# A change to a kernel

A Trainium2 kernel in raw Bass. Each change is traced through the code before it is run; then its result is given, and at the end why.

## The inputs

From the reference program:

~~~python
D_MODEL = 1024
BATCH = 1
SEQ = 2048
DEPTH = 1
HEAD_DIM = 64
MIX_WIDTH = D_MODEL
A_WIDTH = MIX_WIDTH // 4
A_HEADS = A_WIDTH // HEAD_DIM
CHUNK = 128
B_WIDTH = MIX_WIDTH // 2
B_HEADS = B_WIDTH // HEAD_DIM
B_KV_HEADS = B_HEADS // 4
KV_WIDTH = B_KV_HEADS * HEAD_DIM
WINDOW = 128
BLOCK = WINDOW
N_BUCKETS = 32
MAX_DISTANCE = 128
C_WIDTH = MIX_WIDTH - A_WIDTH - B_WIDTH
CONV_WIDTH = 31
IN_WIDTH = 2 * A_WIDTH + B_WIDTH + 2 * KV_WIDTH + 2 * C_WIDTH
N_EXPERTS = 32
N_GROUPS = 4
EXPERTS_PER_GROUP = N_EXPERTS // N_GROUPS
TOP_K = 2
D_EXPERT = D_MODEL // 2
MOE_BLOCK = 128
ALPHA = (2 * DEPTH) ** 0.25
BETA = (8 * DEPTH) ** -0.25
LN_EPS = 1e-5
ADA_SCALE = 0.2
NEG_INF = -1e30
kernel_name = 'hybrid_gmlp_swa_conformer_grouped_moe_encoder'
_drawn_inputs = setup_inputs
def setup_inputs(seed: int = 0) -> dict:
    key = jax.random.key(seed)
    ks = iter(jax.random.split(key, 40))
    def nrm(shape, s=1.0):
        return s * jax.random.normal(next(ks), shape, jnp.float32)
    L = DEPTH
    return {
        'x': nrm((BATCH, SEQ, D_MODEL)),
        'c': nrm((BATCH, D_MODEL)),
        'ada_w': nrm((L, D_MODEL, 6 * D_MODEL), ADA_SCALE * D_MODEL ** -0.5),
        'ada_b': nrm((L, 6 * D_MODEL), 0.02),
        'w_in': nrm((L, D_MODEL, IN_WIDTH), D_MODEL ** -0.5),
        'b_in': nrm((L, IN_WIDTH), 0.02),
        'gmlp_ln_g': 1.0 + nrm((L, A_WIDTH), 0.02),
        'gmlp_ln_b': nrm((L, A_WIDTH), 0.02),
        'gmlp_ws': nrm((L, A_HEADS, CHUNK, CHUNK), CHUNK ** -0.5),
        'gmlp_bs': 1.0 + nrm((L, A_HEADS, CHUNK), 0.02),
        'attn_sink': nrm((L, B_HEADS), 0.5),
        'conv_w': nrm((L, CONV_WIDTH, C_WIDTH), CONV_WIDTH ** -0.5),
        'conv_b': nrm((L, C_WIDTH), 0.02),
        'conv_ln_g': 1.0 + nrm((L, C_WIDTH), 0.02),
        'conv_ln_b': nrm((L, C_WIDTH), 0.02),
        'w_out': nrm((L, MIX_WIDTH, D_MODEL), BETA * MIX_WIDTH ** -0.5),
        'b_out': nrm((L, D_MODEL), 0.02),
        'ln_mix_g': 1.0 + nrm((L, D_MODEL), 0.02),
        'ln_mix_b': nrm((L, D_MODEL), 0.02),
        'w_gate': nrm((L, N_EXPERTS, D_MODEL, D_EXPERT), D_MODEL ** -0.5),
        'w_up': nrm((L, N_EXPERTS, D_MODEL, D_EXPERT), D_MODEL ** -0.5),
        'w_down': nrm((L, N_EXPERTS, D_EXPERT, D_MODEL), BETA * D_EXPERT ** -0.5),
        'ln_ffn_g': 1.0 + nrm((L, D_MODEL), 0.02),
        'ln_ffn_b': nrm((L, D_MODEL), 0.02),
        'rel_bias': nrm((N_BUCKETS, B_HEADS), 0.5),
        'router_w': nrm((D_MODEL, N_EXPERTS), D_MODEL ** -0.5),
        'router_bias': nrm((N_EXPERTS,), 0.01),
    }
def setup_inputs(seed=0):
    import zlib
    import numpy as np
    out = dict(_drawn_inputs(seed))
    spreads = {}
    factors = {'gmlp_ln_g': 3.631,
     'gmlp_ln_b': 4.599,
     'gmlp_bs': 3.406,
     'attn_sink': 8.0,
     'conv_ln_g': 3.731,
     'conv_ln_b': 6.593,
     'ln_ffn_g': 2.827,
     'ln_ffn_b': 2.91}
    for name, (base, spread) in spreads.items():
        noise = np.random.default_rng([zlib.crc32(name.encode()), seed]).standard_normal(out[name].shape)
        drawn = base * np.exp(spread * noise) if base else spread * noise
        out[name] = __import__('jax').numpy.asarray(drawn.astype(out[name].dtype))
    for name, factor in factors.items():
        out[name] = (out[name] * factor).astype(out[name].dtype)
    return out
~~~

## The kernel

This version passes the check below. Parts that the changes do not touch are left out, as marked.

~~~python
import math
from contextlib import ExitStack
import numpy as np
import concourse.bass as bass
from concourse import mybir
ALU = mybir.AluOpType
ACT = mybir.ActivationFunctionType
AX = mybir.AxisListType
F32 = mybir.dt.float32
F32R = mybir.dt.float32r
I32 = mybir.dt.int32
P = 128
D = 1024
SEQ = 2048
TILES = SEQ // P
DC = D // P
HD = 64
A_W, A_HEADS = 256, 4
B_W, B_HEADS, KV_HEADS = 512, 8, 2
C_W, TAPS = 256, 31
HALO = TAPS // 2
CC = C_W // P
# ... lines 23 to 29 left out
N_BUCKETS, MAX_DISTANCE = 32, 128
# ... lines 31 to 36 left out
HALF = 512
ROWS = 32
# ... lines 39 to 50 left out
GU_SLOTS, DOWN_SLOTS = 3, 2
GU_BY_ACT, GU_BY_DVE = (1, 3, 5, 7), (0, 2, 4, 6)
# ... lines 53 to 59 stand in the diff
                  ("group_tie", GROUPS * GROUPS), ("e_plus_1", E), ("e_from_32", E), ("block_starts", SLOTS - 1),
                  ("minus_half", 1), ("masked", 1), ("list_column", 2), ("gu_slot_steps", E), ("eps", 1),
# ... lines 62 to 100 left out
    half, exact = N_BUCKETS // 2, N_BUCKETS // 4
# ... lines 102 to 114 left out
    def one(self):
        self.n += 1
        return 1
# ... lines 118 to 126 left out
    if any(not isinstance(value, int) for _, value in waits):
        engine.wait_ge(*met)
    for sem, value in waits:
# ... lines 130 to 132 left out
GATE, VALUE, SGU_V, SGU_U, KEY, VAL, QUERY = range(7)
CHUNK_KINDS = ((GATE, VALUE), (GATE, VALUE), (SGU_V, SGU_V), (SGU_U, SGU_U), (KEY, VAL), (QUERY, QUERY),
               (QUERY, QUERY))
CHUNK_PAIRS = len(CHUNK_KINDS)
CHUNKS = 2 * CHUNK_PAIRS
PER_HALF = 4 * CHUNK_PAIRS
UNITS = 2 * PER_HALF
MACROS = SEQ // HALF
QPAIRS = B_HEADS // 2
EDGE = 32
SPAN = SEQ // 2
CONV_FIRST = (0, SPAN - EDGE // 2)
CONV_COUNT = (SPAN - EDGE // 2, SPAN + EDGE // 2)
LN_WINDOWS = (((0, 512), (512, 496)), ((0, 352), (352, 344), (696, 344)))
# ... lines 147 to 153 stand in the diff
    h, r = divmod(n, PER_HALF)
    return h, r // 4, r % 4 // 2, r % 2
# ... lines 156 to 161 stand in the diff
EMPTIED_BY_DVE = (VALUE, KEY, QUERY)
QUERY_CHUNKS = slice(2 * 5, 2 * 7)
MINUS_SCALE = -HD ** -0.5
def project_tokens(nc, io, keep):
    with ExitStack() as ctx:
        def sb(name, shape, dt=F32):
            return ctx.enter_context(nc.sbuf_tensor(name, shape, dt))
        def sem(name):
            keep["done_semaphores"].append(nc.alloc_semaphore(name=name))
            return keep["done_semaphores"][-1]
        const = keep["const"]
        C = {k: const[:, a:b] for k, (a, b) in CONST.items()}
        ident = C["identity"]
        k_all, v_all, carry = keep["k_all"], keep["v_all"], keep["carry"]
        x_raw = keep["x_raw"]
        x_hi = [sb(f"x_hi_{m}", [P, DC, HALF], F32R) for m in range(2)]
        x_lo = [sb(f"x_lo_{m}", [P, DC, HALF], F32R) for m in range(2)]
        w_raw = [sb(f"w_raw_{i}", [P, DC, P]) for i in range(2)]
        w_hi = [sb(f"w_hi_{i}", [P, DC, P], F32R) for i in range(2)]
        w_lo = [sb(f"w_lo_{i}", [P, DC, P], F32R) for i in range(2)]
        sig = sb("sig", [P, 2, HALF])
        y_win = sb("y_win", [P, CC, EDGE + SPAN + EDGE // 2])
        conv = sb("conv", [P, CC, SPAN + EDGE // 2])
        gelu_v, gelu_u = sb("gelu_v", [P, 2, HALF]), sb("gelu_u", [P, 2, HALF])
# ... lines 186 to 189 left out
        tmp = sb("sgu_tmp", [P, 2, HALF])
        std = sb("conv_std", [P, SPAN + EDGE // 2])
        v_stat = sb("v_stat", [P, 4, 6])
        v_mean = sb("v_mean", [P, 4, 2])
        v_var, v_rstd = sb("v_var", [P, 4]), sb("v_rstd", [P, 4])
# ... lines 195 to 201 stand in the diff
        g_bs = sb("g_bs_rows", [P, A_HEADS, P])
        g_gain = sb("g_gain", [P, 2])
        g_shift = sb("g_shift", [P, A_W])
        g_bias = sb("g_bias", [P, 2, P])
        cw = sb("cw", [P, CC, TAPS + 3])
# ... lines 207 to 213 stand in the diff
                    conv[:, :, :].rearrange("p a b -> p (a b)")[:, 0:2 * D]]
        wo_stage = [x[:, :, :].rearrange("p a b -> p (a b)") for x in (gelu_v, v_nat)]
        wo_stage_hi = gelu_u[:, :, :].rearrange("p a b -> p (a b)")
        gain1 = tmp[:, :, :].rearrange("p a b -> p (a b)")
        ada_late = [x_raw[:, 4 * i:4 * i + 4, :].rearrange("p a b -> p (a b)") for i in range(2)]
        banks = [ctx.enter_context(nc.psum_tensor(f"proj_bank{b}", [P, HALF], F32)) for b in range(8)]
# ... lines 220 to 227 stand in the diff
            sem("late_used"), sem("rows_read"), sem("rows_ready"), sem("rows_stored"))
        toe_filled, toe_ready, toe_stored, toe_spread = (
# ... lines 230 to 234 left out
        bias_filled, bias_ready = sem("bias_filled"), sem("bias_ready")
        x_landed = [sem(f"x_landed_{i}") for i in range(4)]
        x_mod_act, x_mod_dve, x_high, x_low = sem("x_mod_act"), sem("x_mod_dve"), sem("x_high"), sem("x_low")
        w_landed = [sem(f"w_landed_{i}") for i in range(2)]
        w_high, w_low = sem("w_high"), sem("w_low")
        filled, act_emptied, dve_emptied, kq_high = (
# ... lines 241 to 246 left out
        conv_steps, dve_steps = sem("conv_steps"), sem("dve_steps")
# ... lines 248 to 250 left out
        cat_high, cat_low = sem("cat_high"), sem("cat_low")
        cat_stored = [sem(f"cat_stored_{i}") for i in range(2)]
# ... lines 253 to 258 stand in the diff
            h, m = divmod(macro, 2)
            return h * (4 + 2 * len(LN_WINDOWS[0])) + 2 * m + c
# ... lines 261 to 275 left out
        def _(sp):
            sp.dma_start(ada_c[:, :], io["c"]).then_inc(consts_landed, 16)
            sp.dma_start(const[:, :], io["const"]).then_inc(consts_landed, 16)
# ... lines 279 to 288 stand in the diff
                    sp.wait_ge(w_low, c - 1)
                sp.dma_start(w_raw[side][:, :, :].rearrange("p a b -> p (a b)"), io["w_in"][2 * p + side]
                             ).then_inc(w_landed[side], 16)
            def load_x(macro, piece):
                sp.dma_start(x_raw[:, 2 * piece:2 * piece + 2, :].rearrange("p a b -> p (a b)"),
                             io["xT"][macro, :, 2 * HALF * piece:2 * HALF * (piece + 1)]
# ... lines 295 to 301 stand in the diff
            def store_cat(index, dst):
                sp.wait_ge(cat_low, index + 1)
                for hl in range(2):
                    sp.dma_start(dst(hl), cat_stage[:, index % 2, hl, 0:dst(hl).shape[-1]] if len(dst(hl).shape) == 2
                                 else cat_stage[:, index % 2, hl, :].rearrange("p (t c) -> p t c", c=P)
                                 ).then_inc(cat_stored[index % 2], 16)
# ... lines 308 to 322 left out
            def store_q(n):
                h, p, m, side = unit_of(n)
                at = units_up_to(n, (QUERY,)) - 1
                sp.wait_ge(dve_emptied, units_up_to(n, EMPTIED_BY_DVE))
                for hl in range(2):
# ... lines 328 to 340 stand in the diff
                h, p, m, side = unit_of(n)
# ... lines 342 to 357 stand in the diff
                if h == 0 and r == 20:
# ... lines 359 to 365 stand in the diff
                if h == 0 and r == 27:
                    for piece in range(4):
                        sp.wait_ge(x_low, 2 * DC + 2 * (piece + 1))
# ... lines 369 to 372 left out
                if h == 1 and r == 6:
                    sp.wait_ge(toe_spread, 16)
                    sp.wait_ge(x_low, DC * MACROS)
# ... lines 376 to 388 left out
            for slot in range(2):
                sp.wait_ge(cat_stored[slot], 16 * N_STAGED)
                sp.wait_ge(q_stored[slot], 16 * units_up_to(UNITS - 1, (QUERY,)))
            sp.wait_ge(yc_stored, 16 * len(late_cat))
            sp.wait_ge(rows_stored, 32)
# ... lines 394 to 417 stand in the diff
                    else:
                        pe.wait_ge(dve_emptied, units_up_to(n - 3, EMPTIED_BY_DVE))
                pe.wait_ge(w_low, chunk_of(h, p, side) + 1)
                for k in range(DC):
                    if p == 0 and side == 0:
                        pe.wait_ge(x_low, DC * macro + k + 1)
                    mm(bank[:, :], w_hi[side][:, k, :], x_hi[m][:, k, :], start=(k == 0), stop=False)
                    mm(bank[:, :], w_hi[side][:, k, :], x_lo[m][:, k, :], start=False, stop=False)
                    last = mm(bank[:, :], w_lo[side][:, k, :], x_hi[m][:, k, :], start=False, stop=(k == DC - 1))
                last.then_inc(filled, 1)
# ... lines 428 to 435 stand in the diff
                    last = mm(banks[ADA_BANK][32 * q:32 * q + 32, :], ada_silu[:, k:k + 1].to_broadcast([P, 32]),
                              ada_late[i % 2][:, q * HALF:(q + 1) * HALF], start=(k == 0), stop=(k == DC - 1))
                last.then_inc(late_used, 1)
            def transpose_sgu(macro):
                pe.wait_ge(act_emptied, units_up_to(PER_HALF * (macro // 2) + 9 + 2 * (macro % 2), EMPTIED_BY_ACT))
# ... lines 441 to 447 left out
                for i in range(4):
                    for c in range(2):
                        at = (i % 2) * A_W + c * P
                        last = tr(banks[V_BANKS[i // 2]][:, at:at + P], gelu_v[:, c, i * P:(i + 1) * P], ident)
                last.then_inc(vT_filled, 1)
            def mix(macro):
                pe.wait_ge(v_norm_ready, macro + 1)
                if macro > 0:
# ... lines 456 to 462 stand in the diff
                            head = 2 * c + hh
                            last = mm(banks[MIX_BANKS[c]][HD * hh:HD * hh + HD, i * P:(i + 1) * P],
                                      v_nat[:, i, head * HD:(head + 1) * HD], g_ws[:, head, :], start=True, stop=True)
                last.then_inc(mix_filled, 1)
            def transpose_val(macro):
                pe.wait_ge(act_emptied, units_up_to(PER_HALF * (macro // 2) + 17 + 2 * (macro % 2), EMPTIED_BY_ACT))
# ... lines 469 to 488 left out
            def conv_var(h):
                for w in range(len(LN_WINDOWS[h])):
                    n = LN_WINDOWS[h][w][1]
                    pe.wait_ge(sq_ready, windows_before(h, w) + 1)
                    for c in range(CC):
# ... lines 494 to 502 stand in the diff
                    transpose_sgu(2 * h)
# ... lines 504 to 517 left out
        def _(dve):
            tt, ts, stt, copy = (nc.vector.tensor_tensor, nc.vector.tensor_scalar, nc.vector.scalar_tensor_tensor,
                                 nc.vector.tensor_copy)
            steps = Count()
            steps.begin(0)
            def after():
                dve.wait_ge(dve_steps, steps.now())
            def low(out, raw, high):
                return tt(out, raw, high, ALU.subtract)
# ... lines 527 to 551 stand in the diff
                if CHUNK_KINDS[p][side] == QUERY:
                    stt(w_lo[side][:, :, :], w_raw[side][:, :, :], MINUS_SCALE, w_hi[side][:, :, :].bitcast(F32),
# ... lines 554 to 579 stand in the diff
                        done = CC * TAPS * h + TAPS * c + tap
# ... lines 581 to 586 stand in the diff
                        else:
                            dve.wait_ge(conv_steps, done)
                            stt(out, y_source(h, c, tap), cw[:, c, tap:tap + 1], out, ALU.mult, ALU.add
                                ).then_inc(conv_steps, 1)
                        yield tap
            def normalise_sgu(macro):
                dve.wait_ge(vT_filled, macro + 1)
                for i in range(4):
                    bank = banks[V_BANKS[i // 2]]
                    last = nc.vector.bn_stats(v_stat[:, i, :], bank[:, (i % 2) * A_W:(i % 2 + 1) * A_W])
                last.then_inc(dve_steps, steps.one())
# ... lines 598 to 655 left out
            def split_yc(h):
                for w in range(len(LN_WINDOWS[h])):
                    n = LN_WINDOWS[h][w][1]
                    for c in range(CC):
                        index = yc_index(h, w, c)
                        dve.wait_ge(cat_high, index + 1)
                        low(cat_stage[:, index % 2, 1, 0:n].bitcast(F32R), conv[:, c, conv_cols(h, w)],
                            cat_stage[:, index % 2, 0, 0:n]).then_inc(cat_low, 1)
            for h in range(2):
                taps = convolve(h)
# ... lines 666 to 672 stand in the diff
                    chunk = 2 * p + side
                    bias = b_in[:, chunk:chunk + 1]
                    if kind == VALUE:
                        if h == 1 and p == 0 and m == 0:
# ... lines 677 to 683 stand in the diff
                            ).then_inc(dve_emptied, 1)
                    elif kind == KEY:
# ... lines 686 to 695 left out
                    if WO_AT <= n < WO_AT + 2 * WO_ROWS:
                        k, low_part = divmod(n - WO_AT, 2)
                        if low_part:
                            dve.wait_ge(wo_high, k + 1)
                            stage = wo_stage[k % 2]
                            low(stage.bitcast(F32R), stage, wo_stage_hi).then_inc(wo_low, 1)
# ... lines 702 to 709 left out
                    if m == 1 and next_pair(h, p)[0] < 2:
                        split_w(*next_pair(h, p), side)
# ... lines 712 to 719 stand in the diff
                        dve.wait_ge(rows_read, part + 1)
                        rows = slice(0, P // 2) if part == 0 else slice(0, P)
# ... lines 722 to 745 left out
            split_late_yc(2)
# ... lines 747 to 760 stand in the diff
            def split_w(h, p, side):
# ... lines 762 to 791 stand in the diff
                act.wait_ge(val_filled, macro + 1)
                nc.scalar.copy(v_all[:, 4 * macro:4 * macro + 4, :].rearrange("p a b -> p (a b)"),
                               banks[VAL_BANK][:, :]).then_inc(val_emptied, 1)
            def high_ya(macro):
                for c in range(2):
                    index = ya_index(macro, c)
                    act.wait_ge(ya_ready, 2 * macro + c + 1)
                    if index >= 2:
                        act.wait_ge(cat_stored[index % 2], 32 * (index // 2))
                    nc.scalar.copy(cat_stage[:, index % 2, 0, :].bitcast(F32R), gelu_u[:, c, :]).then_inc(cat_high, 1)
# ... lines 802 to 805 left out
            def root(h):
                for w in range(len(LN_WINDOWS[h])):
                    act.wait_ge(var_filled, windows_before(h, w) + 1)
                    af(std[:, conv_cols(h, w)], banks[LN_BANKS[w]][:, 0:LN_WINDOWS[h][w][1]], ACT.Sqrt,
                       bias=C["eps"]).then_inc(std_ready, 1)
# ... lines 811 to 825 left out
            def late_silu(w):
                cols, n, at = conv_cols(1, w), LN_WINDOWS[1][w][1], windows_before(1, w)
                act.wait_ge(norm_ready, at + 1)
                for c in range(CC):
                    last = af(conv[:, c, cols], conv[:, c, cols], ACT.Silu, bias=cw[:, c, TAPS + 2:TAPS + 3],
                              scale=cw[:, c, TAPS + 1:TAPS + 2])
# ... lines 832 to 835 left out
                else:
                    act.wait_ge(vT_filled, MACROS)
                    act.wait_ge(cat_low, N_STAGED)
                    act.wait_ge(dve_emptied, units_up_to(PER_HALF + 7, EMPTIED_BY_DVE))
                act.wait_ge(silu_ready, at + 1)
# ... lines 841 to 843 left out
            for n in range(UNITS):
                h, p, m, side = unit_of(n)
                r = n % PER_HALF
                if n == UNITS - 2:
                    late_silu(0)
# ... lines 849 to 860 stand in the diff
                        act.wait_ge(vT_filled, macro)
# ... lines 862 to 889 stand in the diff
                    split_w(*next_pair(h, p), side)
                if WO_AT <= n < WO_AT + 2 * WO_ROWS and (n - WO_AT) % 2 == 0:
                    k = (n - WO_AT) // 2
                    act.wait_ge(wo_scaled, k + 1)
                    if k > 0:
# ... lines 895 to 902 stand in the diff
                    for k in range(DC):
                        split_x(2, k)
                if h == 0 and r == 27:
                    for k in range(DC):
                        modulate(3, k)
                        act.wait_ge(x_mod_act, BEFORE_X2 + DC + k + 1)
# ... lines 909 to 952 left out
        def sb(name, shape, dt=F32):
            return ctx.enter_context(nc.sbuf_tensor(name, shape, dt))
        def sem(name):
            return ctx.enter_context(nc.semaphore(name))
        const = keep["const"]
        C = {k: const[:, a:b] for k, (a, b) in CONST.items()}
        ident = C["identity"]
# ... lines 960 to 1009 left out
        S = [ctx.enter_context(nc.psum_tensor(f"psum_scores{g}", [P, HALF], F32)) for g in range(2)]
# ... lines 1011 to 1021 left out
        x_landed = [sem(f"x_tile_landed_{i}") for i in range(2)]
# ... lines 1023 to 1278 left out
            def low(out, raw, high):
                return tt(out, raw, high, ALU.subtract)
# ... lines 1281 to 1339 left out
            def modulate(t):
                dve.wait_ge(xn_ready, t + 1)
                if t > 0:
                    dve.wait_ge(h2_stored, 16 * t)
                    dve.wait_ge(h2T_filled, 2 * t)
                tt(h2[:, :], xn[:, :], h2_gain[:, :], ALU.mult).then_inc(h2_steps, 1)
                dve.wait_ge(h2_steps, t + 1)
                tt(h2[:, :], h2[:, :], h2_shift[:, :], ALU.add).then_inc(h2_ready, 1)
# ... lines 1348 to 1392 left out
                def after():
                    dve.wait_ge(router_steps, n.now())
# ... lines 1395 to 1501 left out
                def after():
                    dve.wait_ge(table_steps, made.now())
# ... lines 1504 to 1737 left out
        def sb(name, shape, dt=F32):
            return ctx.enter_context(nc.sbuf_tensor(name, shape, dt))
# ... lines 1740 to 1749 left out
        def sb(name, shape, dt=F32):
            return ctx.enter_context(nc.sbuf_tensor(name, shape, dt))
        def sem(name):
            return ctx.enter_context(nc.semaphore(name))
        const = keep["const"]
        C = {k: const[:, a:b] for k, (a, b) in CONST.items()}
        ident = C["identity"]
# ... lines 1757 to 1761 left out
        xT = sb("xT", [P, DC, ROWS])
# ... lines 1763 to 1803 left out
        def blocks(engine, but=0):
# ... lines 1805 to 2142 left out
def build(nc, io):
    with ExitStack() as ctx:
# ... lines 2145 to 2157 left out
        with ExitStack() as mixing:
            keep["k_all"] = mixing.enter_context(nc.sbuf_tensor("k_all", [P, 2, SEQ], F32R))
            keep["v_all"] = mixing.enter_context(nc.sbuf_tensor("v_all", [P, TILES, KV_W], F32))
            keep["x_raw"] = mixing.enter_context(nc.sbuf_tensor("x_raw", [P, DC, HALF], F32))
            keep["q_tile"] = mixing.enter_context(nc.sbuf_tensor("q_tile", [P, 2, QPAIRS, 2, P], F32R))
            keep["band_landed"] = mixing.enter_context(nc.semaphore("band_landed"))
            keep["q_landed"] = [mixing.enter_context(nc.semaphore(f"q_landed_{i}")) for i in range(2)]
# ... lines 2165 to 2167 left out
def kernel(**inputs):
# ... lines 2169 to 2195 left out
    arrays = {
        "const": const,
        "onehot": onehot,
# ... lines 2199 to 2206 stand in the diff
        "b_in": columns(a["b_in"][0][in_order]),
        "g_gain": columns(a["gmlp_ln_g"][0]),
# ... lines 2209 to 2228 left out
    io = {k: nc.dram_tensor(f"in_{k}", v.shape, mybir.dt.from_np(v.dtype), kind="ExternalInput").ap()
          for k, v in arrays.items()}
# ... lines 2231 to 2233 left out
    io["h2"] = nc.dram_tensor("h2_kept", (TILES + PAD_TILES, P, D), F32, kind="Internal").ap()
# ... lines 2235 to 2250 left out
~~~

## The check

Each version is built for the chip and then run in the instruction-level simulator with its race detector on. The run must end, and the outputs must be finite and agree with the reference within bounds. A version can fail by a data race, a semaphore race, a deadlock, NaN or inf, wrong values, a read of memory that it has not written, or a refusal by the build. The simulator fills memory that was never written with NaN and refuses most reads of bytes that still belong to an earlier tile.

## Change 1, to the kernel above

~~~diff
--- before.py
+++ after.py
@@ -53,7 +53,8 @@
 DOWN_BY_ACT, DOWN_BY_DVE = (1, 3), (0, 2)
 ADA_COLS = 6 * D // P
 ADA_PARTS, ADA_RING = 3, 4
-N_PARAMS = 7
+N_PARAMS = 6
+N_CONSTS = 6
 CONST = {}
 _at = 0
 for _name, _n in (("identity", P), ("ones", P), ("mean_c", P), ("earlier", P), ("expert_tie", E * EPG),
@@ -147,7 +148,9 @@
 LN_BANKS = (7, 4, 5)
 TAPS_AT = {4: 3, 5: 3, 6: 3, 7: 3, 8: 4, 9: 4, 10: 2, 11: 3, 12: 1, 13: 2, 14: 3, 15: 2, 16: 4, 17: 4, 18: 3, 19: 4,
            20: 3, 21: 4, 22: 4, 23: 3}
-ADA_AT = 2
+ADA_AT = 4
+FIRST = (0, 2, 1, 3)
+ADA_AHEAD = 2
 WO_AT = 17
 WO_ROWS = DC + 1
 def unit_of(n):
@@ -156,6 +159,10 @@
 def kind_of(n):
     _, p, _, side = unit_of(n)
     return CHUNK_KINDS[p][side]
+def filled_by(n):
+    return FIRST.index(n) + 1 if n < len(FIRST) else n + 1
+def bank_of(n):
+    return 3 if n == 3 else n % 3
 def units_up_to(n, kinds):
     return sum(kind_of(i) in kinds for i in range(n + 1))
 EMPTIED_BY_ACT = (GATE, SGU_V, SGU_U, VAL)
@@ -195,7 +202,7 @@
         ada_c, ada_sig, ada_silu = sb("ada_c", [P, DC]), sb("ada_sig", [P, DC]), sb("ada_silu", [P, DC])
         ada_b = sb("ada_b_sb", [P, 2 * DC])
         ada_b_rows = sb("ada_b_rows", [P, 2, HALF])
-        mod, mod1 = sb("mod", [P, 2 * DC]), sb("mod1", [P, 2 * DC])
+        mod = sb("mod", [P, 2 * DC])
         mod_rows = sb("mod_rows", [P, 2, HALF])
         b_in = sb("b_in_cols", [P, CHUNKS])
         g_ws = sb("g_ws", [P, A_HEADS, P])
@@ -207,7 +214,8 @@
         relb = sb("relb", [N_BUCKETS + 1, B_HEADS])
         onehot = v_nat[0:N_BUCKETS + 1, 0:2, :].rearrange("p a b -> p (a b)")
         toe = v_nat[0:B_HEADS, 2:4, :].rearrange("p a b -> p (a b)")
-        ada_sum = [gelu_v[:, :, :].rearrange("p a b -> p (a b)"), gelu_u[:, :, :].rearrange("p a b -> p (a b)")]
+        ada_rows = gelu_v[:, 0, 0:2 * P]
+        x_next = [tmp[:, 0, :], tmp[:, 1, :], gelu_u[:, 0, :], gelu_u[:, 1, :]]
         ada_ring = [q_stage[:, :, :, :].rearrange("p a b c -> p (a b c)"),
                     cat_stage[:, :, :, :].rearrange("p a b c -> p (a b c)"),
                     y_win[:, :, :].rearrange("p a b -> p (a b)")[:, 0:2 * D],
@@ -220,8 +228,8 @@
         V_BANKS, MIX_BANKS, VAL_BANK, ADA_BANK = (3, 4), (5, 6), 3, 7
         consts_landed, params_landed = sem("consts_landed"), sem("params_landed")
         ada_landed = [sem(f"ada_landed_{i}") for i in range(ADA_RING)]
-        ada_used, ada_summed, mod_ready, mod1_ready = (
-            sem("ada_used"), sem("ada_summed"), sem("mod_ready"), sem("mod1_ready"))
+        ada_used, ada_copied, ada_summed, mod_ready = (
+            sem("ada_used"), sem("ada_copied"), sem("ada_summed"), sem("mod_ready"))
         ada_sig_ready, ada_silu_ready = sem("ada_sig_ready"), sem("ada_silu_ready")
         late_landed = [sem(f"ada_late_landed_{i}") for i in range(2)]
         late_used, rows_read, rows_ready, rows_stored = (
@@ -253,6 +261,10 @@
         q_bias_ready = sem("q_bias_ready")
         late_cat = [cat_stage[:, 0], cat_stage[:, 1], gelu_v, gelu_u, tmp, sig]
         late_cat_high, late_cat_low, yc_stored = sem("late_cat_high"), sem("late_cat_low"), sem("yc_stored")
+        def x_at(macro, k):
+            return 2 * k + macro + 1 if macro < 2 else DC * macro + k + 1
+        def raw_x(macro, k):
+            return x_next[k % 4] if macro == 1 else x_raw[:, k, :]
         def windows_before(h, w):
             return sum(len(LN_WINDOWS[i]) for i in range(h)) + w
         def ya_index(macro, c):
@@ -279,10 +291,16 @@
             sp.dma_start(ada_b[:, :], io["ada_b"]).then_inc(consts_landed, 16)
             sp.dma_start(relb[:, :], io["relb"]).then_inc(consts_landed, 16)
             sp.dma_start(onehot, io["onehot"]).then_inc(consts_landed, 16)
-            for k in range(DC):
+            def load_ada(k):
                 if k >= ADA_RING:
                     sp.wait_ge(ada_used, k - ADA_RING + 1)
                 sp.dma_start(ada_ring[k % ADA_RING], io["ada_w"][k]).then_inc(ada_landed[k % ADA_RING], 16)
+            def load_pair(k):
+                if k >= 4:
+                    sp.wait_ge(x_low, x_at(1, k - 4))
+                for macro in range(2):
+                    sp.dma_start(raw_x(macro, k), io["xT"][macro, :, HALF * k:HALF * (k + 1)]
+                                 ).then_inc(x_landed[k % 4], 16)
             def load_w(h, p, side):
                 c = chunk_of(h, p, side)
                 if c >= 2:
@@ -295,7 +313,7 @@
                              ).then_inc(x_landed[piece], 16)
             def load_late(i):
                 if i < 2:
-                    sp.wait_ge(x_low, DC + 4 * (i + 1))
+                    sp.wait_ge(x_low, x_at(0, 4 * i + 3))
                 else:
                     sp.wait_ge(late_used, i - 1)
                 sp.dma_start(ada_late[i % 2], io["ada_w"][DC + i]).then_inc(late_landed[i % 2], 16)
@@ -328,13 +346,20 @@
                     sp.dma_start(io["q"][8 * h + 4 * m:8 * h + 4 * m + 4, :, 2 * (p - 5) + side, hl, :].rearrange(
                         "t p n -> p t n"), q_stage[:, at % 2, hl, :].rearrange("p (t c) -> p t c", c=P)
                         ).then_inc(q_stored[at % 2], 16)
+            load_ada(0)
             load_w(0, 0, 0)
+            load_ada(1)
             load_w(0, 0, 1)
-            for piece in range(4):
-                load_x(0, piece)
-            for piece in range(4):
-                sp.wait_ge(x_low, 2 * (piece + 1))
-                load_x(1, piece)
+            for k in range(DC):
+                if k + ADA_AHEAD < DC:
+                    load_ada(k + ADA_AHEAD)
+                load_pair(k)
+            sp.dma_start(g_ws[:, :, :], io["g_ws"]).then_inc(params_landed, 16)
+            sp.dma_start(g_bs[:, :, :], io["g_bs"]).then_inc(params_landed, 16)
+            sp.dma_start(g_gain[:, :], io["g_gain"]).then_inc(params_landed, 16)
+            sp.dma_start(g_shift[:, :], io["g_shift"]).then_inc(params_landed, 16)
+            sp.dma_start(cw[:, :, :], io["cw"]).then_inc(params_landed, 16)
+            sp.dma_start(ada_b_rows[:, :, :], io["ada_b_rows"]).then_inc(params_landed, 16)
             sp.wait_ge(toe_ready, 1)
             sp.dma_start(io["toe_row"], toe).then_inc(toe_stored, 16)
             for n in range(UNITS):
@@ -342,16 +367,16 @@
                 r = n % PER_HALF
                 if m == 0 and next_pair(h, p)[0] < 2:
                     load_w(*next_pair(h, p), side)
-                if h == 0 and r < 2 * DC:
-                    load_late(r)
+                if h == 0 and ADA_AT - 2 <= r < ADA_AT - 2 + 2 * DC:
+                    load_late(r - ADA_AT + 2)
                 if n > 0 and kind_of(n - 1) == QUERY:
                     store_q(n - 1)
                 if r == 14:
                     store_ya(2 * h)
                 if r == 16:
                     store_ya(2 * h + 1)
-                if h == 0 and r in (11, 19):
-                    part = 0 if r == 11 else 1
+                if h == 0 and r in (13, 21):
+                    part = 0 if r == 13 else 1
                     sp.wait_ge(rows_ready, part + 1)
                     sp.dma_start(io["mods"][2 * part:2 * part + 2, :].rearrange("a (b n) -> (a b) n", n=HALF),
                                  mod_rows[0:P:32, part, :]).then_inc(rows_stored, 16)
@@ -359,7 +384,7 @@
                     sp.wait_ge(toe_stored, 16)
                     sp.dma_start(io["toe"].ap(), io["toe_row"].unsqueeze(1).to_broadcast([B_HEADS, P, 4 * P])
                                  ).then_inc(toe_spread, 16)
-                if h == 0 and r == 17:
+                if h == 0 and r == 19:
                     for piece in range(4):
                         sp.wait_ge(late_used, 2 * DC - 1 + piece // 2)
                         load_x(2, piece)
@@ -394,24 +419,56 @@
         @block.tensor
         def _(pe):
             mm, tr = nc.tensor.matmul, nc.tensor.transpose
-            pe.wait_ge(consts_landed, 16 * 5)
+            pe.wait_ge(consts_landed, 16 * N_CONSTS)
             mm(banks[4][0:B_HEADS, :], relb[:, :], onehot, start=True, stop=True).then_inc(toe_filled, 1)
-            pe.wait_ge(params_landed, 16 * N_PARAMS)
-            for c in range(2):
-                for hh in range(2):
-                    rows, head = slice(HD * hh, HD * hh + HD), 2 * c + hh
-                    out = banks[5][rows, c * P:(c + 1) * P]
-                    mm(out, g_shift[:, head * HD:(head + 1) * HD], g_ws[:, head, :], start=True, stop=False)
-                    last = mm(out, ident[:, 0:1].to_broadcast([P, HD]), g_bs[:, head, :], start=False, stop=True)
-            last.then_inc(bias_filled, 1)
-            pe.wait_ge(ada_used, DC)
-            for at in range(2 * DC):
-                last = mm(banks[6][:, at:at + 1], ada_sum[at // DC][:, (at % DC) * P:(at % DC + 1) * P],
-                          C["ones"][:, 0:1], start=True, stop=True)
-            last.then_inc(ada_summed, 1)
+            pe.wait_ge(ada_silu_ready, 1)
+            def sum_ada(k):
+                pe.wait_ge(ada_landed[k % ADA_RING], 16 * (k // ADA_RING + 1))
+                for j in range(DC):
+                    q = j % 4
+                    last = mm(banks[ADA_BANK][32 * q:32 * q + 32, 0:2 * P], ada_silu[:, j:j + 1].to_broadcast([P, 32]),
+                              ada_ring[k % ADA_RING][:, 2 * P * j:2 * P * (j + 1)], start=(j < 4), stop=(j >= 4))
+                last.then_inc(ada_used, 1)
+            def turn_ada(k):
+                pe.wait_ge(ada_copied, k + 1)
+                for part in range(2):
+                    last = mm(banks[6][:, 2 * k + part:2 * k + part + 1], ada_rows[:, part * P:(part + 1) * P],
+                              C["mean_c"][:, 0:1], start=True, stop=True)
+                last.then_inc(ada_summed, 1)
+            def project_first(k):
+                for n in (0, 1, 2, 3) if k < DC - 1 else FIRST:
+                    _, _, m, side = unit_of(n)
+                    bank = banks[bank_of(n)]
+                    if k == 0 and m == 0:
+                        pe.wait_ge(w_low, side + 1)
+                    if side == 0:
+                        pe.wait_ge(x_low, x_at(m, k))
+                    mm(bank[:, :], w_hi[side][:, k, :], x_hi[m][:, k, :], start=(k == 0), stop=False)
+                    mm(bank[:, :], w_hi[side][:, k, :], x_lo[m][:, k, :], start=False, stop=False)
+                    last = mm(bank[:, :], w_lo[side][:, k, :], x_hi[m][:, k, :], start=False, stop=(k == DC - 1))
+                    if k == DC - 1:
+                        last.then_inc(filled, 1)
+            for k in range(ADA_AHEAD):
+                sum_ada(k)
+                turn_ada(k)
+            for k in range(DC):
+                if k + ADA_AHEAD < DC:
+                    sum_ada(k + ADA_AHEAD)
+                project_first(k)
+                if k + ADA_AHEAD < DC:
+                    turn_ada(k + ADA_AHEAD)
+            def shift_bias():
+                pe.wait_ge(params_landed, 16 * N_PARAMS)
+                for c in range(2):
+                    for hh in range(2):
+                        rows, head = slice(HD * hh, HD * hh + HD), 2 * c + hh
+                        out = banks[5][rows, c * P:(c + 1) * P]
+                        mm(out, g_shift[:, head * HD:(head + 1) * HD], g_ws[:, head, :], start=True, stop=False)
+                        last = mm(out, ident[:, 0:1].to_broadcast([P, HD]), g_bs[:, head, :], start=False, stop=True)
+                last.then_inc(bias_filled, 1)
             def project(n):
                 h, p, m, side = unit_of(n)
-                macro, bank = 2 * h + m, banks[n % 3]
+                macro, bank = 2 * h + m, banks[bank_of(n)]
                 if n >= 3:
                     if kind_of(n - 3) in EMPTIED_BY_ACT:
                         pe.wait_ge(act_emptied, units_up_to(n - 3, EMPTIED_BY_ACT))
@@ -428,8 +485,6 @@
             def sum_late(i):
                 part, k = divmod(i, DC)
                 pe.wait_ge(late_landed[i % 2], 16 * (i // 2 + 1))
-                if i == 0:
-                    pe.wait_ge(ada_silu_ready, 1)
                 if i == DC:
                     pe.wait_ge(rows_read, 1)
                 for q in range(4):
@@ -456,7 +511,7 @@
                     pe.wait_ge(mix_emptied, 2 * macro)
                 else:
                     pe.wait_ge(bias_ready, 1)
-                    pe.wait_ge(mod_ready, 1)
+                    pe.wait_ge(mod_ready, DC)
                 for c in range(2):
                     for i in range(4):
                         for hh in range(2):
@@ -494,9 +549,11 @@
                         last = mm(banks[LN_BANKS[w]][:, 0:n], C["mean_c"], y_win[:, c, conv_cols(h, w)],
                                   start=(c == 0), stop=(c == CC - 1))
                     last.then_inc(var_filled, 1)
-            for n in range(UNITS):
+            for n in range(len(FIRST), UNITS):
                 project(n)
                 h, r = divmod(n, PER_HALF)
+                if n == 6:
+                    shift_bias()
                 if h == 0 and ADA_AT <= r < ADA_AT + 2 * DC:
                     sum_late(r - ADA_AT)
                 if r == 10:
@@ -527,25 +584,17 @@
             dve.wait_ge(ada_sig_ready, 1)
             tt(ada_silu[:, :], ada_c[:, :], ada_sig[:, :], ALU.mult).then_inc(ada_silu_ready, 1)
             dve.wait_ge(ada_silu_ready, 1)
-            for k in range(DC):
-                dve.wait_ge(ada_landed[k % ADA_RING], 16 * (k // ADA_RING + 1))
-                if k > 0:
-                    dve.wait_ge(ada_used, k)
-                for half in range(2):
-                    piece = ada_ring[k % ADA_RING][:, half * D:(half + 1) * D]
-                    if k == 0:
-                        last = ts(ada_sum[half], piece, ada_silu[:, 0:1], None, ALU.mult)
-                    else:
-                        last = stt(ada_sum[half], piece, ada_silu[:, k:k + 1], ada_sum[half], ALU.mult, ALU.add)
-                last.then_inc(ada_used, 1)
-            nc.vector.memset(y_win[:, :, 0:EDGE], 0.0).then_inc(dve_steps, steps.one())
-            nc.vector.memset(y_win[:, :, EDGE + SPAN:], 0.0).then_inc(dve_steps, steps.one())
+            dve.wait_ge(consts_landed, 16 * N_CONSTS)
+            ts(ada_b[:, DC:2 * DC], ada_b[:, DC:2 * DC], 1.0, None, ALU.add).then_inc(dve_steps, steps.one())
             nc.vector.memset(carry[:, :], 0.0).then_inc(dve_steps, steps.one())
-            dve.wait_ge(ada_summed, 1)
-            tt(mod[:, :], banks[6][:, 0:2 * DC], ada_b[:, :], ALU.add).then_inc(mod_ready, 1)
-            dve.wait_ge(mod_ready, 1)
-            ts(mod1[:, :], mod[:, :], 1.0, None, ALU.add).then_inc(mod1_ready, 1)
-            dve.wait_ge(mod1_ready, 1)
+            after()
+            def copy_ada(k):
+                dve.wait_ge(ada_used, k + 1)
+                copy(ada_rows, banks[ADA_BANK][:, 0:2 * P]).then_inc(ada_copied, 1)
+            def finish_mod(k):
+                dve.wait_ge(ada_summed, k + 1)
+                stt(mod[:, :].rearrange("p (s k) -> p s k", s=2)[:, :, k], banks[6][:, 2 * k:2 * k + 2], C_W / 32,
+                    ada_b[:, :].rearrange("p (s k) -> p s k", s=2)[:, :, k], ALU.mult, ALU.add).then_inc(mod_ready, 1)
             def split_w(h, p, side):
                 c = chunk_of(h, p, side)
                 dve.wait_ge(w_high, c + 1)
@@ -554,26 +603,31 @@
                         ALU.mult, ALU.subtract).then_inc(w_low, 1)
                 else:
                     low(w_lo[side][:, :, :], w_raw[side][:, :, :], w_hi[side][:, :, :].bitcast(F32)).then_inc(w_low, 1)
-            def modulate(macro, k):
-                dve.wait_ge(x_landed[k // 2], 16 * (macro + 1))
-                ts(x_raw[:, k, :], x_raw[:, k, :], mod1[:, DC + k:DC + k + 1], mod[:, k:k + 1], ALU.mult, ALU.add
+            def modulate_next(k):
+                dve.wait_ge(x_landed[k % 4], 32 * (k // 4 + 1))
+                dve.wait_ge(mod_ready, k + 1)
+                ts(raw_x(1, k), raw_x(1, k), mod[:, DC + k:DC + k + 1], mod[:, k:k + 1], ALU.mult, ALU.add
                    ).then_inc(x_mod_dve, 1)
             def split_x(macro, k):
-                dve.wait_ge(x_high, DC * macro + k + 1)
-                low(x_lo[macro % 2][:, k, :], x_raw[:, k, :], x_hi[macro % 2][:, k, :].bitcast(F32)
+                dve.wait_ge(x_high, x_at(macro, k))
+                low(x_lo[macro % 2][:, k, :], raw_x(macro, k), x_hi[macro % 2][:, k, :].bitcast(F32)
                     ).then_inc(x_low, 1)
-            def first_x(macro):
-                for k in range(1, DC, 2):
-                    modulate(macro, k)
-                    split_x(macro, k - 1)
-                    split_x(macro, k)
+            copy_ada(0)
+            finish_mod(0)
+            copy_ada(1)
             split_w(0, 0, 0)
-            first_x(0)
             split_w(0, 0, 1)
-            dve.wait_ge(bias_filled, 1)
-            copy(g_bias[:, :, :].rearrange("p a b -> p (a b)"), banks[5][:, 0:2 * P]).then_inc(bias_ready, 1)
-            first_x(1)
-            dve.wait_ge(params_landed, 16 * N_PARAMS)
+            for k in range(DC):
+                modulate_next(k)
+                split_x(0, k)
+                split_x(1, k)
+                if k + ADA_AHEAD < DC:
+                    copy_ada(k + ADA_AHEAD)
+                if k + 1 < DC:
+                    finish_mod(k + 1)
+            dve.wait_ge(ada_used, DC)
+            nc.vector.memset(y_win[:, :, 0:EDGE], 0.0).then_inc(dve_steps, steps.one())
+            nc.vector.memset(y_win[:, :, EDGE + SPAN:], 0.0).then_inc(dve_steps, steps.one())
             def convolve(h):
                 for c in range(CC):
                     for tap in range(TAPS):
@@ -581,6 +635,7 @@
                         out = conv[:, c, 0:CONV_COUNT[h]]
                         if tap == 0:
                             after()
+                            dve.wait_ge(params_landed, 16 * N_PARAMS)
                             dve.wait_ge(dve_emptied, units_up_to(PER_HALF * h + 4 * c + 3, EMPTIED_BY_DVE))
                             ts(out, y_source(h, c, 0), cw[:, c, 0:1], cw[:, c, TAPS:TAPS + 1], ALU.mult, ALU.add
                                ).then_inc(conv_steps, 1)
@@ -666,7 +721,7 @@
                 for r in range(PER_HALF):
                     n = PER_HALF * h + r
                     _, p, m, side = unit_of(n)
-                    macro, kind, bank = 2 * h + m, kind_of(n), banks[n % 3]
+                    macro, kind, bank = 2 * h + m, kind_of(n), banks[bank_of(n)]
                     if n == UNITS - 1:
                         split_late_yc(0)
                         split_late_yc(1)
@@ -677,7 +732,7 @@
                             dve.wait_ge(var_filled, len(LN_WINDOWS[0]))
                             copy(y_win[:, :, 0:EDGE], y_win[:, :, SPAN:SPAN + EDGE]).then_inc(dve_steps, steps.one())
                             after()
-                        dve.wait_ge(filled, n + 1)
+                        dve.wait_ge(filled, filled_by(n))
                         dve.wait_ge(act_emptied, units_up_to(n - 1, EMPTIED_BY_ACT))
                         at = EDGE + HALF * m
                         stt(y_win[:, p, at:at + HALF], bank[:, :], bias, sig[:, m, :], ALU.add, ALU.mult
@@ -712,8 +767,11 @@
                     if h == 1 and r == 0:
                         for k in range(DC):
                             split_x(3, k)
-                    if h == 0 and r in (9, 18):
-                        part = 0 if r == 9 else 1
+                    if n == 6:
+                        dve.wait_ge(bias_filled, 1)
+                        copy(g_bias[:, :, :].rearrange("p a b -> p (a b)"), banks[5][:, 0:2 * P]).then_inc(bias_ready, 1)
+                    if h == 0 and r in (11, 20):
+                        part = 0 if r == 11 else 1
                         dve.wait_ge(late_used, DC * (part + 1))
                         tt(mod_rows[:, part, :], banks[ADA_BANK][:, :], ada_b_rows[:, part, :], ALU.add
                            ).then_inc(rows_read, 1)
@@ -747,14 +805,8 @@
         @block.scalar
         def _(act):
             af = nc.scalar.activation
-            act.dma_start(b_in[:, :], io["b_in"]).then_inc(params_landed, 16)
-            act.dma_start(g_ws[:, :, :], io["g_ws"]).then_inc(params_landed, 16)
-            act.dma_start(g_bs[:, :, :], io["g_bs"]).then_inc(params_landed, 16)
-            act.dma_start(g_gain[:, :], io["g_gain"]).then_inc(params_landed, 16)
-            act.dma_start(g_shift[:, :], io["g_shift"]).then_inc(params_landed, 16)
-            act.dma_start(cw[:, :, :], io["cw"]).then_inc(params_landed, 16)
-            act.dma_start(ada_b_rows[:, :, :], io["ada_b_rows"]).then_inc(params_landed, 16)
-            act.wait_ge(consts_landed, 16 * 5)
+            act.dma_start(b_in[:, :], io["b_in"]).then_inc(consts_landed, 16)
+            act.wait_ge(consts_landed, 16 * N_CONSTS)
             af(ada_sig[:, :], ada_c[:, :], ACT.Sigmoid).then_inc(ada_sig_ready, 1)
             act.wait_ge(toe_filled, 1)
             nc.scalar.mul(toe, banks[4][0:B_HEADS, :], -1.0).then_inc(toe_ready, 1)
@@ -762,30 +814,28 @@
                 c = chunk_of(h, p, side)
                 act.wait_ge(w_landed[side], 16 * (c // 2 + 1))
                 if c >= 2:
-                    act.wait_ge(filled, PER_HALF * (c - 2 >= CHUNKS) + 4 * ((c - 2) % CHUNKS // 2) + 2 + side + 1)
+                    act.wait_ge(filled, filled_by(PER_HALF * (c - 2 >= CHUNKS) + 4 * ((c - 2) % CHUNKS // 2) + 2 + side))
                 if CHUNK_KINDS[p][side] == QUERY:
                     nc.scalar.mul(w_hi[side][:, :, :], w_raw[side][:, :, :], MINUS_SCALE).then_inc(w_high, 1)
                 else:
                     nc.scalar.copy(w_hi[side][:, :, :], w_raw[side][:, :, :]).then_inc(w_high, 1)
             def modulate(macro, k):
-                act.wait_ge(x_landed[k // 2], 16 * (macro + 1))
+                act.wait_ge(x_landed[k // 2], 64 + 16 * (macro - 1))
                 af(x_raw[:, k, :], x_raw[:, k, :], ACT.Identity, bias=mod[:, k:k + 1],
-                   scale=mod1[:, DC + k:DC + k + 1]).then_inc(x_mod_act, 1)
+                   scale=mod[:, DC + k:DC + k + 1]).then_inc(x_mod_act, 1)
             def split_x(macro, k):
-                nc.scalar.copy(x_hi[macro % 2][:, k, :], x_raw[:, k, :]).then_inc(x_high, 1)
-            def first_x(macro):
-                for k in range(0, DC, 2):
-                    modulate(macro, k)
-                    act.wait_ge(x_mod_act, DC // 2 * macro + k // 2 + 1)
-                    split_x(macro, k)
-                    act.wait_ge(x_mod_dve, DC // 2 * macro + k // 2 + 1)
-                    split_x(macro, k + 1)
+                nc.scalar.copy(x_hi[macro % 2][:, k, :], raw_x(macro, k)).then_inc(x_high, 1)
             split_w(0, 0, 0)
             split_w(0, 0, 1)
-            act.wait_ge(mod1_ready, 1)
-            first_x(0)
-            first_x(1)
-            act.wait_ge(params_landed, 16 * N_PARAMS)
+            for k in range(DC):
+                act.wait_ge(mod_ready, k + 1)
+                act.wait_ge(x_landed[k % 4], 32 * (k // 4 + 1))
+                af(x_raw[:, k, :], x_raw[:, k, :], ACT.Identity, bias=mod[:, k:k + 1],
+                   scale=mod[:, DC + k:DC + k + 1]).then_inc(x_mod_act, 1)
+                act.wait_ge(x_mod_act, k + 1)
+                split_x(0, k)
+                act.wait_ge(x_mod_dve, k + 1)
+                split_x(1, k)
             nc.scalar.mul(b_in[:, QUERY_CHUNKS], b_in[:, QUERY_CHUNKS], MINUS_SCALE).then_inc(q_bias_ready, 1)
             BEFORE_X2 = DC
             def keep_val(macro):
@@ -849,12 +899,12 @@
                 if n == UNITS - 1:
                     late_silu(1)
                     late_silu(2)
-                kind, bank, macro = kind_of(n), banks[n % 3], 2 * h + m
+                kind, bank, macro = kind_of(n), banks[bank_of(n)], 2 * h + m
                 bias = b_in[:, 2 * p + side:2 * p + side + 1]
                 if kind == GATE:
                     if n >= 4:
                         act.wait_ge(dve_emptied, units_up_to(n - 3 if p == 1 else n - PER_HALF + 5, EMPTIED_BY_DVE))
-                    act.wait_ge(filled, n + 1)
+                    act.wait_ge(filled, filled_by(n))
                     af(sig[:, m, :], bank[:, :], ACT.Sigmoid, bias=bias).then_inc(act_emptied, 1)
                 elif kind == SGU_V:
                     if macro > 0:
@@ -862,28 +912,28 @@
                     if macro == 2:
                         act.wait_ge(wo_hi_stored, 16 * WO_ROWS)
                         act.wait_ge(wo_lo_stored[0], 16 * (WO_ROWS - WO_ROWS // 2))
-                    act.wait_ge(filled, n + 1)
+                    act.wait_ge(filled, filled_by(n))
                     af(gelu_v[:, side, :], bank[:, :], ACT.Gelu_apprx_tanh, bias=bias).then_inc(act_emptied, 1)
                 elif kind == SGU_U:
                     if macro > 0:
                         act.wait_ge(cat_low, ya_index(macro - 1, side) + 1)
-                    act.wait_ge(filled, n + 1)
+                    act.wait_ge(filled, filled_by(n))
                     af(gelu_u[:, side, :], bank[:, :], ACT.Gelu_apprx_tanh, bias=bias).then_inc(act_emptied, 1)
                 elif kind == KEY:
-                    act.wait_ge(filled, n + 1)
+                    act.wait_ge(filled, filled_by(n))
                     af(k_all[:, 0, HALF * macro:HALF * (macro + 1)], bank[:, :], ACT.Identity, bias=bias
                        ).then_inc(kq_high, 1)
                 elif kind == VAL:
                     if macro > 0:
                         act.wait_ge(val_filled, macro)
-                    act.wait_ge(filled, n + 1)
+                    act.wait_ge(filled, filled_by(n))
                     af(val_T[:, :], bank[:, :], ACT.Identity, bias=bias).then_inc(act_emptied, 1)
                 elif kind == QUERY:
                     act.wait_ge(q_bias_ready, 1)
                     at = units_up_to(n, (QUERY,)) - 1
                     if at >= 2:
                         act.wait_ge(q_stored[at % 2], 32 * (at // 2))
-                    act.wait_ge(filled, n + 1)
+                    act.wait_ge(filled, filled_by(n))
                     af(q_stage[:, at % 2, 0, :].bitcast(F32R), bank[:, :], ACT.Identity, bias=bias
                        ).then_inc(kq_high, 1)
                 if m == 1 and next_pair(h, p)[0] < 2:
@@ -895,8 +945,8 @@
                         act.wait_ge(wo_hi_stored, 16 * k)
                     nc.scalar.copy(wo_stage_hi.bitcast(F32R) if k < DC else wo_stage_hi, wo_stage[k % 2]
                                    ).then_inc(wo_high, 1)
-                if h == 0 and r in (20, 21):
-                    for k in range(DC // 2 * (r - 20), DC // 2 * (r - 19)):
+                if h == 0 and r in (22, 23):
+                    for k in range(DC // 2 * (r - 22), DC // 2 * (r - 21)):
                         modulate(2, k)
                 if h == 0 and r == 25:
                     act.wait_ge(x_mod_act, BEFORE_X2 + DC)
@@ -2199,8 +2249,9 @@
         "x": x.reshape(TILES, P, D),
         "xT": x.reshape(MACROS, HALF, DC, P).transpose(0, 3, 2, 1).reshape(MACROS, P, DC * HALF),
         "c": a["c"].reshape(DC, P).T,
-        "ada_w": a["ada_w"][0].reshape(DC, P, ADA_PARTS, 2 * D).transpose(2, 0, 1, 3).reshape(
-            ADA_PARTS * DC, P, 2 * D),
+        "ada_w": np.concatenate([
+            a["ada_w"][0][:, 0:2 * D].reshape(DC, P, 2, DC, P).transpose(3, 1, 0, 2, 4).reshape(DC, P, 2 * D),
+            a["ada_w"][0][:, 2 * D:].reshape(DC, P, ADA_PARTS - 1, 2 * D).transpose(2, 0, 1, 3).reshape(-1, P, 2 * D)]),
         "ada_b": a["ada_b"].reshape(ADA_COLS, P).T[:, 0:2 * DC],
         "ada_b_rows": np.broadcast_to(late_b.transpose(1, 0, 2)[:, None], (4, P // 4, 2, HALF)).reshape(P, 2, HALF),
         "w_in": a["w_in"][0][:, in_order].reshape(DC, P, CHUNKS, P).transpose(2, 1, 0, 3).reshape(CHUNKS, P, DC * P),
~~~

### Trace

1. Hunks in order.
- Constants: `N_PARAMS` 7→6, `N_CONSTS` = 6, `ADA_AT` 2→4, `FIRST`, `ADA_AHEAD`.
- Helpers: `filled_by`, `bank_of` (unit 3 moves to bank 3).
- Buffers: `mod1` and `ada_sum` go; `ada_rows` lies on gelu_v, `x_next` on tmp and gelu_u. `ada_copied` replaces `mod1_ready`.
- SP: `load_ada`, `load_pair`, late loads at r 2..17, row stores at 13 and 21, `load_x(2)` at 19, six parameter loads.
- PE: `sum_ada` (bank 7), `turn_ada` (bank 6), `project_first` (banks 0–3), `shift_bias` at n=6 (bank 5).
- DVE: +1 folded into ada_b, `copy_ada`, `finish_mod`, interleaved macros 0 and 1, later memsets, bias copy at n=6.
- ACT: b_in onto `consts_landed`, new first loop, `filled_by` waits, macro 2 modulation at r 22 and 23.
- Host: `ada_w` reordered.

2. Is the ada arithmetic right? Host row k is [P, j, s, c], so columns `2*P*j:2*P*(j+1)` hold chunk j's 128 shifts and 128 scales. `sum_ada` puts j and j+4 into quadrant j%4, with start at j<4. The Trainium skill's PSUM page makes the clear per bank × quadrant, so the four open groups do not disturb each other. Each quadrant holds 32 equal rows. `turn_ada` multiplies by mean_c, whose use in a mean over CC=2 chunks implies 1/256. The result is 32/256 of the sum, and `C_W / 32` = 8 restores it. Bank 6 columns 2k, 2k+1 go to mod columns k and 8+k, and ada_b's second half already carries +1, ordered by `after()`. The values agree. Late rows: reshape (8,P,2,2D) transposed gives index 8 + 8*part + k, matching `DC + i`.

3. Operands: the stt has in0 in PSUM, in1 in SBUF, a float immediate and a stepped fp32 SBUF output; one PSUM input is legal. The ring pieces are fp32 SBUF matmul operands, also legal.

4. Can bank 7 or ada_rows be overwritten early? PE order is sum 0, turn 0, sum 1, turn 1, then sum(k+2), project k, turn(k+2). `turn_ada(k)` waits `ada_copied` k+1, so sum(k+1) follows the copy. `copy_ada(k)` waits `ada_used` k+1, incremented by a matmul behind turn(k-1); matmuls complete in program order. The last, k=7, is copied before turn(7), so `sum_late(0)` at r=4 is clear too.

5. Bank 6: turn(k+1) against finish_mod(k)? For k=0, copy(1) stands behind finish_mod(0) on DVE, and turn(1) waits `ada_copied` 2; ordered. In loop trip 0 DVE issues copy(2), then finish_mod(1), reading columns 2:4. PE's turn(2), writing columns 4:6, waits only `ada_copied` 3. No semaphore orders finish_mod(1) before turn(2), and both touch one bank and all quadrants. The bytes are disjoint. In time, copy(2) follows split_x(1,0), and PE must still run units 2 and 3 for k=0, six 512-column matmuls (over 1.2 µs), gated by `x_low` 2. Copy and finish take a few hundred ns. If ada data is late, sum(2) precedes all twelve matmuls, and the margin is larger. Trips 1..5 have the same shape. So there is no byte race and the actual accesses stay apart, but the bank order rests on timing: a residual risk.

6. Startup progress. SP: ada 0, w, ada 1, w, then ada 2/pair 0, ada 3/pair 1, ada 4 (`ada_used` 1)/pair 2, and so on. Pair 4 waits `x_low` 2, pair 7 waits 8. DVE trip 0 needs `ada_used` 3, from sum(2) before project 0; trip 1's copy(3) needs sum(3), after turn(2), which needs copy(2), already done. finish_mod(2) needs turn(2). The last, finish_mod(7) in trip 6, needs turn(7) in PE trip 5, which needs copy(7) from DVE trip 5. No cycle.

7. x counts. DVE and ACT emit macro 0 then 1 per k: 2k+1, 2k+2, matching `x_at`; the total of 16 meets `DC*macro + k + 1` at macro 2. Each `x_landed` gets 32 per pair and is waited at 32 and 64; the second pair starts only after `x_low` 2k'+2, which follows both engines' waits. Macro 2 then waits 80 and macro 3 waits 96, with 16 each. `x_mod_act` reaches 8 = `BEFORE_X2`.

8. In-place hazards: DVE's own modulated x_next is read after `x_high`, which follows ACT's `x_mod_dve` wait. ACT waits `x_mod_act` before its copy. `load_late(0)` overwrites x_raw 0..3 after `x_low` 7, the k=3 macro 0 split; `load_late(1)` after 15. Macro 1 is not in x_raw, so both close.

9. First units: trip 7 fills in order 0,2,1,3, so filled_by gives 1,3,2,4. ACT overwrites w_hi[0] at filled 2, when units 0 and 2 are done; w_hi[1] at 4. DVE's w_lo write follows w_high. Groups interleave across four separate banks, so starts do not clash.

10. Banks: project(4) waits unit 1, project(5) waits unit 2. project(6) enters bank 0 after unit 3's DVE empty, which itself waited `act_emptied` through unit 2, covering unit 0. The same wait frees bank 3 before transpose_sgu at r=10. Bank 5 is filled after project(6) and copied by DVE at n=6; mix waits `bias_ready`, and `mod_ready` 8 for bank 6.

11. Ring overlays: y_win is memset after `ada_used` 8; the first tap calls `after()`. conv, q_stage and cat_stage writers come after filled units, later on PE than sum(7). gelu_v's first SGU_V write is unit 8, gelu_u's unit 12. How tmp and v_nat are first reused is left out, but those uses belong to gate_sgu and finish_sgu, after r=8.

12. Constants: SP's five plus ACT's b_in make 96, waited whole. Six parameter DMAs make 96; PE waits before g_ws, DVE before cw and thereby before ada_b_rows at r=11. ACT lost its wait; its printed cw use follows `norm_ready` from DVE.

13. Late shift: PE i=7 falls at r=11 and DVE's `late_used` 8 is at r=11; i=8 at r=12 waits `rows_read` 1. i=15 falls at r=19, with SP's `late_used` 16 at r=19 and DVE at r=20. project(19) needs weights already requested at r=12,13. SP's r=19 loads serve ACT at r=22. Bank 7's later LN use needs convolution taps finished at r=23, behind DVE's r=20 read. No cycle shows.

14. Weighing: counts, order and values all close. The riskiest access is `turn_ada(k+1)` in bank 6 beside `finish_mod(k)`. The bytes differ, and the matmuls of `project_first`, gated by `x_low`, hold them apart in time; a detector demanding semaphore order per bank would report B. The forecast is a pass.

Verdict before the run: it passes the check (chance of passing: 77 in 100).

### Result

The version failed with a data race.

~~~text
PsumBankConflict: PSUM bank conflict (core 0): PE WRITE(proj_bank6) and the earlier DVE READ(proj_bank6) both use PSUM bank 6, partitions 0-31, and nothing orders them: the earlier instruction is DVE instruction #13 and engine PE is only synchronized with DVE instructions through #12.
Prior Instruction I-2193 : DVE TensorScalarPtr wait:S[ada_summed]>=2 out=[dt.float32@mod_set+1:[[16, 128], [8, 2]]] in=[dt.float32@proj_bank6_set+2:[[512, 128], [1, 2]], 8, dt.float32@ada_b_sb_set+1:[[16, 128], [8, 2]]] op0=AluOpType.mult reverse0=False op1=AluOpType.add reverse1=False apply_transpose=False is_tensor_scalar_addr=False is_scalar_tensor_tensor=True is_tensor_tensor_scan=False negate_second_output=False  update:S[mod_ready]++1
Current Instruction I-371 :  PE Matmult wait:S[ada_copied]>=3 out=[dt.float32@proj_bank6_set+4:[[512, 128], [1, 1]]] in=[dt.float32@const_set+256:[[1270, 128], [1, 1]], dt.float32@gelu_v_set:[[1024, 128], [1, 128]]] start_tensor_calc=True stop_tensor_calc=True tile_size=(128, 128) tile_position=(0, 0) 
~~~

## Trying a fix

Step 5 found it: the message's `ada_summed` >= 2 is `finish_mod(1)`, its `ada_copied` >= 3 is `turn_ada(2)`, both in bank 6, and only timing separates them. PE must wait on `mod_ready` k before `turn_ada(k)` for every later trip too.

~~~diff
--- before.py
+++ after.py
@@ -432,4 +432,6 @@
             def turn_ada(k):
                 pe.wait_ge(ada_copied, k + 1)
+                if k > 0:
+                    pe.wait_ge(mod_ready, k)
                 for part in range(2):
                     last = mm(banks[6][:, 2 * k + part:2 * k + part + 1], ada_rows[:, part * P:(part + 1) * P],
~~~

`mod_ready` k is the increment of `finish_mod(k - 1)`, so its read of bank 6 ends before `turn_ada(k)` writes there. That read needs only `turn_ada(k - 1)`, already issued, and `copy_ada(k)`, which the old wait requires, so no cycle arises. `mod_ready` rises on DVE alone, in order. The remaining risk is a second fault in the left-out uses of `tmp` or `v_nat`, or in the shifted late schedule. Chance of passing: 80 in 100.

The patched version passed the check.

The run confirms that waiting on `mod_ready` closes the race; the patched version was not run on a chip. The patch cures the fault and gives up overlap between `turn_ada(k)` and `finish_mod(k - 1)`. At k = 1 the wait adds nothing: `finish_mod(0)` stands before `copy_ada(1)`, so there it does not need `copy_ada(k)`. Issuing `finish_mod(k + 1)` before `copy_ada(k + ADA_AHEAD)` would also mend it (not run).

## Why change 1 failed

Two engines' accesses to one PSUM bank and the same 32-partition quadrant need a semaphore order, whatever their columns: the check's race detector judges by bank and partitions, and its message names "PSUM bank 6, partitions 0-31". A signal sent by an earlier instruction of the reader does not supply that order. Before the change, all the sums of bank 6 were written in one batch, read once after `ada_summed`, and `mix` waited on `mod_ready` before it wrote there.

On a chip, the Trainium skill's PSUM page says a TensorE write and a VectorE read of one bank × quadrant at the same time raise `PSUM_COLLISION` and mostly give wrong data. Six matmuls of `project_first(0)` follow the `x_low` 2 wait and probably separate the two, but no semaphore guarantees it, so harm is possible rather than settled (not run).

The trace in hindsight. Step 5 found the exact pair and the missing order, then set it aside because "the actual accesses stay apart", and step 14 treated a check by bank as a mere possibility. Step 14's "counts, order and values all close" is false for the order, which step 5 had left open. The check runs with a race detector, and the Trainium skill's PSUM page says to guard with semaphores by bank × quadrant, not by address. That rule and the printed waits were enough to forecast a failure by a data race.

Step 11 says how `tmp` and `v_nat` are first reused is left out, then assigns those uses anyway; the writes that this close rests on are not printed.

These counts of steps 6, 7 and 12 hold: `x_low` 2 for pair 4 and 8 for pair 7, `x_landed` 80 and 96, `consts_landed` 96.

To carry over. When two engines share a PSUM bank, check that semaphores order each access, directly or through other instructions, against the other engine's accesses to the same bank and 32-partition quadrant, even at other columns. An increment by an instruction issued before an access does not cover that access, and an estimate of time is not an order.
